# A change to a kernel

A Trainium2 kernel in raw Bass. Each change is traced through the code before it is run; then its result is given, and at the end why.

## The inputs

From the reference program:

~~~python
D_MODEL = 1024
BATCH = 1
SEQ = 512
DEPTH = 2
N_EVEN = (DEPTH + 1) // 2
N_ODD = DEPTH // 2
HEAD_DIM = 64
D_CONV_A = D_MODEL // 2
N_FOX_HEADS = (D_MODEL // 2) // HEAD_DIM
D_FOX = N_FOX_HEADS * HEAD_DIM
SHORT_CONV_WIDTH = 3
CONFORMER_CONV_WIDTH = 31
BLOCK_Q = 128
_FF_RAW = -(-8 * D_MODEL // 3)
D_FF = -(-_FF_RAW // 256) * 256
RMS_EPS = 1e-6
LN_EPS = 1e-5
OFF_GB = 0
OFF_GC = OFF_GB + D_CONV_A
OFF_XA = OFF_GC + D_CONV_A
OFF_Q = OFF_XA + D_CONV_A
OFF_K = OFF_Q + D_FOX
OFF_V = OFF_K + D_FOX
OFF_F = OFF_V + D_FOX
D_IN_EVEN = OFF_F + N_FOX_HEADS
N_A_LAYERS = DEPTH // 2
N_B_LAYERS = DEPTH - N_A_LAYERS
HG_EXPAND = 128
HG_HEADS = D_MODEL // HG_EXPAND
HG_DV = D_MODEL // HG_HEADS
HG_CHUNK = 32
ATT_HEAD_DIM = 64
ATT_Q_HEADS = D_MODEL // ATT_HEAD_DIM
ATT_KV_HEADS = 2
ATT_GROUP = ATT_Q_HEADS // ATT_KV_HEADS
WINDOW = 128
D_FF_2 = 2816
CONV_WIDTH = 3
EPS = 1e-6
F32 = jnp.float32
_drawn_inputs = setup_inputs
def setup_inputs(seed=0):
    out = dict(first_inputs(seed))
    for name, value in second_inputs(seed + 1).items():
        if name != "x":
            out[name + "_2"] = value
    return out
def setup_inputs(seed=0):
    import zlib
    import numpy as np
    out = dict(_drawn_inputs(seed))
    spreads = {}
    factors = {'b_pw1': 4.04,
     'ln_b': 4.315,
     'hg_norm_2': 6.962,
     'hg_lb_logits_2': 8.0,
     'hg_out_norm_2': 8.0,
     'kv_norm_2': 8.0,
     'attn_norm_2': 8.0,
     'attn_sinks_2': 8.0,
     'ffn_norm_2': 5.213,
     'ffn_conv_b_2': 8.0,
     'final_norm_2': 2.837}
    for name, (base, spread) in spreads.items():
        noise = np.random.default_rng([zlib.crc32(name.encode()), seed]).standard_normal(out[name].shape)
        drawn = base * np.exp(spread * noise) if base else spread * noise
        out[name] = __import__('jax').numpy.asarray(drawn.astype(out[name].dtype))
    for name, factor in factors.items():
        out[name] = (out[name] * factor).astype(out[name].dtype)
    return out
~~~

## The kernel

This version passes the check below. Parts that the changes do not touch are left out, as marked.

~~~python
from contextlib import ExitStack
import concourse.bass as bass
from concourse import mybir
F32 = mybir.dt.float32
F32R = mybir.dt.float32r
U32 = mybir.dt.uint32
ALU = mybir.AluOpType
ACT = mybir.ActivationFunctionType
AX_X = mybir.AxisListType.X
P = 128
T = 512
D = 1024
KC = D // P
TT = T // P
FF = 2816
FC = FF // P
FOX_HEADS, FOX_DIM = 8, 64
HG_HEADS = 8
SWA_HEADS, SWA_DIM, WINDOW = 16, 64, 128
SHORT_TAPS, LONG_TAPS, FFN_TAPS = 3, 31, 3
RMS_EPS, LN_EPS = 1e-6, 1e-5
LOW_ROW = 32
NEVER = -1e30
LEVELS = (1, 2, 4, 8, 16, 32, 64)
RING = 4
AHEAD = 3
# ... lines 27 to 32 stand in the diff
    ("a_q", 4), ("a_k", 4), ("a_v", 4), ("a_conv", 12), ("a_out", 8), ("a_ffn_in", 2 * FC), ("a_ffn_out", FC),
    ("b_in", 16), ("b_out", 8), ("b_ffn_in", 2 * FC), ("b_ffn_out", FC),
    ("c_fq", 16), ("c_i", 8), ("c_g", 8), ("c_out", 8), ("c_ffn_in", 2 * FC), ("c_ffn_out", FC),
    ("d_kv", 2), ("d_q", 8), ("d_out", 8), ("d_ffn_in", 2 * FC), ("d_ffn_out", FC),
)
def starts(parts):
    at, out = 0, {}
    for name, n in parts:
        out[name] = at
        at += n
    return out, at
SLOT, N_SLOTS = starts(SLOT_PARTS)
VEC_PARTS = (
# ... lines 46 to 48 left out
    ("hg_norm", KC), ("lb_logits", 2 * KC), ("hg_out_norm", 1), ("kv_norm", KC), ("attn_norm", KC),
# ... lines 50 to 53 left out
STATS = ("a_pre", "a_post", "a_fpre", "a_fpost", "b_pre", "b_post", "b_fpre", "b_fpost",
         "c_pre", "c_fpre", "d_pre", "d_fpre", "final")
DIRECT = ("b_var", "c_head")
ORDER = STATS[:5] + ("b_var",) + STATS[5:9] + ("c_head",) + STATS[9:]
SQ, _ = starts([(s, KC) for s in ORDER])
LATE = ("a_post", "a_fpost", "b_post", "b_fpost", "final")
ACC, _ = starts([(s, KC - 2 if s in LATE else KC - 1) for s in STATS])
POST, _ = starts([(s, DVE_NORMS) for s in LATE[:4]])
SUM, _ = starts([(s, 1) for s in STATS])
USED, _ = starts([(s, KC) for s in DIRECT])
RS, _ = starts([(s, HG_HEADS if s == "c_head" else 1) for s in ORDER])
# ... lines 65 to 71 stand in the diff
FULL, _ = starts([(s, 6) for s in "abcd"])
HID, _ = starts([(s, FC) for s in "abcd"])
CONVG, _ = starts([(s, 2 * FC) for s in "cd"])
def tap_order(chunks, per_slot):
    items, done, at, made = [], {}, 0, 0
# ... lines 77 to 94 left out
    while tap(KC):
        pass
    for c in PE_CHUNKS:
        last = ("slot", 2 * c + 3) if c < KC - 1 else ("gated", c)
        items.insert(items.index(last) + 4, ("low", c))
    return items, done
def build(nc, weights, vectors, squares, select_d, masks_d, x_t, out_t):
    with ExitStack() as ctx:
        def sb(name, shape, dt, where=ctx):
            return where.enter_context(nc.sbuf_tensor(name, shape, dt))
        def sem(name):
            return ctx.enter_context(nc.semaphore(name))
# ... lines 107 to 109 left out
        u_hi = sb("u_hi", [P, KC, T], F32R)
        u_lo = sb("u_lo", [P, KC, T], F32R)
        with ExitStack() as landing:
            raw = sb("raw", [P, RING, D], F32, landing)
        w_lo = sb("w_lo", [P, RING, D], F32R)
        w_hi = sb("w_hi", [P, RING, D], F32R)
        sq = sb("sq", [P, 2, T], F32)
        ut = sb("ut", [P, 2, T], F32)
        acc = sb("acc", [P, T], F32)
        rs = sb("rs", [P, T], F32)
        vec = sb("vec", [P, N_VEC], F32)
        identity = sb("identity", [P, P], F32)
        ident = identity[:, :]
# ... lines 123 to 125 left out
        rs_tok = sb("rs_tok", [P, TT], F32)
        eps = sb("eps", [P, 2], F32)
# ... lines 128 to 162 left out
        with ExitStack() as hgrn:
# ... lines 164 to 168 left out
            cf = sb("cf", [P, HG_HEADS, T], F32, hgrn)
            cv = sb("cv", [P, TT, D], F32, hgrn)
            cg = sb("cg", [P, KC, T], F32, hgrn)
            ca = sb("ca", [P, 4, T], F32, hgrn)
# ... lines 173 to 176 left out
        with ExitStack() as swa:
            dq = sb("dq", [P, KC, T], F32, swa)
            dk = sb("dk", [P, 2, T], F32, swa)
            dv = sb("dv", [P, TT, P], F32, swa)
# ... lines 181 to 189 left out
        bank = [ctx.enter_context(nc.psum_tensor(f"bank{i}", [P, T], F32)) for i in range(8)]
        STAT, TOK_STAT = bank[4], bank[5]
        raw_landed = [sem(f"raw_landed{j}") for j in range(RING)]
        hi_ready, w_ready, slot_done = sem("hi_ready"), sem("w_ready"), sem("slot_done")
        x_landed = [sem(f"x_landed{c}") for c in range(KC)]
        gain_landed, vec_landed, consts_landed, mask_landed, dist_landed = (sem(n) for n in (
            "gain_landed", "vec_landed", "consts_landed", "mask_landed", "dist_landed"))
        acc_ready, sum_full, scaled_ready, t2_ready = sem("acc_ready"), sem("sum_full"), sem("scaled_ready"), sem("t2_ready")
        wf_ready, wt_ready, zh_ready, zl_ready, dg_ready, dg_used, tap_full, tap_evac = (sem(n) for n in (
            "wf_ready", "wt_ready", "zh_ready", "zl_ready", "dg_ready", "dg_used", "tap_full", "tap_evac"))
        consts_made = sem("consts_made")
        sq_ready, sq_used, rs_ln, rs_ready = sem("sq_ready"), sem("sq_used"), sem("rs_ln"), sem("rs_ready")
        ut_ready, uh_ready, u_ready = sem("ut_ready"), sem("uh_ready"), sem("u_ready")
        made_ready, normed_0, normed, h_ready = (sem(n) for n in ("made_ready", "normed_0", "normed", "h_ready"))
        out_full = sem("out_full")
        gate_ready, ht_ready, hh_ready, hid_ready = sem("gate_ready"), sem("ht_ready"), sem("hh_ready"), sem("hid_ready")
        gconv0_ready, gconv_ready = sem("gconv0_ready"), sem("gconv_ready")
        scaled_out, y_ready, yp_ready, y_stored = (sem(n) for n in ("scaled_out", "y_ready", "yp_ready", "y_stored"))
        a_evac, f_full, f_read, f_exp, f_ln, logf, c_ready = (sem(n) for n in (
            "a_evac", "f_full", "f_read", "f_exp", "f_ln", "logf", "c_ready"))
        gc_evac, gc_ready, z_ready, sconv = sem("gc_evac"), sem("gc_ready"), sem("z_ready"), sem("sconv")
        qk_evac, qkh_ready, qkl_ready, f_evac, c_high, c_low, zeroed, rounded = (sem(n) for n in ("qk_evac", "qkh_ready", "qkl_ready", "f_evac", "c_high", "c_low", "zeroed", "rounded"))
        tok_full, tok_ln, tok_ready = sem("tok_full"), sem("tok_ln"), sem("tok_ready")
        scores_ready, max_ready, exp_ready, inv_ready, p_ready = (sem(n) for n in (
            "scores_ready", "max_ready", "exp_ready", "inv_ready", "p_ready"))
        pt_full, pt_ready, o_ready, oh_ready, ol_ready = (sem(n) for n in (
            "pt_full", "pt_ready", "o_ready", "oh_ready", "ol_ready"))
        b_evac, b_sig, bz_ready, taps, pool_taps, pool_prod, pool_bias, mean_full, mean_ready, xc_ready, yn_ready = (sem(n) for n in (
            "b_evac", "b_sig", "bz_ready", "taps", "pool_taps", "pool_prod", "pool_bias", "mean_full", "mean_ready", "xc_ready", "yn_ready"))
        lb_step, c_evac, c_sig, c_qkf, i_evac, g_evac, g_ready = (sem(n) for n in (
# ... lines 220 to 226 stand in the diff
            "dpt_full", "dpt_ready", "do_ready", "doh_ready", "dol_ready"))
        def col(name, i=0, n=1):
            return vec[:, VEC[name] + i:VEC[name] + i + n]
        def window_bank(n, e):
# ... lines 231 to 234 left out
        def pre_gain(split, c):
            name, at = {"a_pre": ("mix_pre", 0), "b_pre": ("mix_pre", KC), "c_pre": ("hg_norm", 0), "d_kv": ("kv_norm", 0),
                        "d_q": ("attn_norm", 0), "a_fpre": ("ffn_pre", 0), "b_fpre": ("ffn_pre", KC),
                        "c_fpre": ("ffn_norm_2", 0), "d_fpre": ("ffn_norm_2", KC)}[split]
            return col(name, at + c)
# ... lines 240 to 247 left out
        def ffn_full(eng, l, n):
# ... lines 249 to 251 left out
            else:
                eng.wait_ge(slot_done, SLOT[f"{l}_ffn_out"] + HALF * (half + 1))
# ... lines 254 to 256 left out
        def _(sp):
            def load(s, j, n):
                sp.dma_start(raw[:, j, :], weights[n]).then_inc(raw_landed[j], 16)
# ... lines 260 to 273 left out
            with sp.Fori(1, N_SLOTS // RING) as i:
                for j in range(RING):
                    sp.wait_ge(slot_done, RING * (i - 1) + j + 1)
                    sp.dma_start(raw[:, j, :], weights[bass.ds(RING * i + j, 1)].rearrange("o p n -> p (o n)"))\
                      .then_inc(raw_landed[j], 16)
            for n in range(N_SLOTS - N_SLOTS % RING, N_SLOTS):
                sp.wait_ge(slot_done, n - RING + 1)
# ... lines 281 to 289 left out
        def _(pool):
            def low_part(s, j):
                pool.wait_ge(hi_ready, s + 1)
                pool.tensor_tensor(w_lo[:, j, :], raw[:, j, :], w_hi[:, j, :].bitcast(F32), ALU.subtract)\
                    .then_inc(w_ready, 1)
            def low_parts(a, b):
                if b - a >= RING:
                    with pool.Fori(0, (b - a) // RING) as i:
                        for n in range(RING):
                            low_part(RING * i + a + n, (a + n) % RING)
                for s in range(b - (b - a) % RING, b):
                    low_part(s, s % RING)
            def norm_output(stat):
                pool.wait_ge(rs_ready, RS[stat] + 1)
                pool.wait_ge(made_ready, MADE[f"{stat[0]}_{'ffn' if 'f' in stat else 'mix'}"] + KC)
                for c in range(DVE_NORMS, KC):
                    pool.tensor_tensor(m[:, c, :], m[:, c, :], rs[:, :], ALU.mult).then_inc(normed, 1)
            def conv_tap(c, tap):
                w = col("w_dw", tap * KC + c).to_broadcast([P, T])
# ... lines 309 to 311 left out
                    pool.tensor_tensor(by[:, c, :], bz[:, c, 0:T], w, ALU.mult).then_inc(pool_taps, 1)
                    return
                after(pool, pool_taps, n if tap > 1 else 0)
                pool.tensor_tensor(bprod[:, :], bz[:, c, tap:tap + T], w, ALU.mult).then_inc(pool_prod, 1)
# ... lines 316 to 322 stand in the diff
            low_parts(SLOT["b_in"] + AHEAD - 1, SLOT["b_in"] + AHEAD)
            for item in POOL_ITEMS:
                if item[0] == "slot":
                    s = SLOT["b_in"] + AHEAD + item[1]
                    low_part(s, s % RING)
                elif item[0] == "tap":
                    conv_tap(item[1], item[2])
            for c in POOL_CHUNKS:
                pool.wait_ge(pool_taps, POOL_DONE[c, LONG_TAPS - 1])
                pool.tensor_tensor(by[:, c, :], by[:, c, :], col("b_dw", c).to_broadcast([P, T]), ALU.add).then_inc(pool_bias, 1)
            low_parts(SLOT["b_out"] + AHEAD, SLOT["b_ffn_in"] + AHEAD - 1)
            norm_output("b_post")
            low_parts(SLOT["b_ffn_in"] + AHEAD - 1, SLOT["c_fq"] + AHEAD - 1)
            norm_output("b_fpost")
            low_parts(SLOT["c_fq"] + AHEAD - 1, N_SLOTS)
            pool.wait_ge(rs_ready, RS["final"] + 1)
            for c in POOL_LAST:
                pool.wait_ge(scaled_out, c + 1)
                pool.tensor_tensor(m[:, c, :], m[:, c, :], rs[:, :], ALU.mult).then_inc(yp_ready, 1)
        @block.tensor
        def _(pe):
            def product(out, wh, wl, xh, xl, start, stop):
                pe.matmul(out, wh, xh, start=start, stop=False)
                pe.matmul(out, wh, xl, start=False, stop=False)
                return pe.matmul(out, wl, xh, start=False, stop=stop)
            def weight(part, j, k, n=P):
                return part[:, j, k * n:(k + 1) * n]
            def chunk(s, i, out, xh, xl, ready=None, ks=range(KC)):
                j = s % RING
                pe.wait_ge(w_ready, s + RING * i + 1)
                for k in ks:
                    if ready:
                        ready(k)
                    last = product(out, weight(w_hi, j, k), weight(w_lo, j, k), xh[:, k, :], xl[:, k, :],
                                   k == 0, k == KC - 1)
                if ks[-1] == KC - 1:
                    last.then_inc(slot_done, 1)
            def two_chunks(s, outs, xh, xl, ready, ready_hi=None):
                pe.wait_ge(w_ready, s + 2)
                for k in range(KC):
                    if k == 0 and ready_hi:
                        ready_hi()
                        for w in (w_hi, w_lo):
                            for e in range(2):
                                pe.matmul(outs[e][:, :], weight(w, (s + e) % RING, 0), xh[:, 0, :], start=w is w_hi, stop=False)
                        ready(0)
                        for e in range(2):
                            pe.matmul(outs[e][:, :], weight(w_hi, (s + e) % RING, 0), xl[:, 0, :], start=False, stop=False)
                        continue
                    ready(k)
                    for e in range(2):
                        j = (s + e) % RING
                        last = product(outs[e][:, :], weight(w_hi, j, k), weight(w_lo, j, k), xh[:, k, :], xl[:, k, :],
                                       k == 0, k == KC - 1)
                        if k == KC - 1:
                            last.then_inc(slot_done, 1)
            def token_major(s, banks, first, final, free=None):
                j = s % RING
                pe.wait_ge(w_ready, s + 1)
                for t in range(TT):
                    if free:
                        free(t)
                    for k in range(2):
                        xs = slice(t * P, (t + 1) * P)
                        kk = 2 * first + k
                        last = product(banks[t][:, :], u_hi[:, kk, xs], u_lo[:, kk, xs],
# ... lines 389 to 391 left out
            def mean_square(name):
# ... lines 393 to 400 left out
                if name in TOK:
                    for t in range(TT):
                        last = pe.matmul(TOK_STAT[:, t:t + 1], acc[:, t * P:(t + 1) * P], ones[:, 0:1], start=True, stop=True)
                    last.then_inc(tok_full, 1)
            def normed_input(name):
                return lambda k: pe.wait_ge(u_ready, SPLIT[name] + k + 1)
# ... lines 407 to 434 left out
            def feed_forward(l):
# ... lines 436 to 450 left out
                def back(half, n, i=0, first=False, final=False):
# ... lines 452 to 456 left out
                    for c in range(4):
                        for kk in range(2):
# ... lines 459 to 462 left out
                            last = product(bank[4 * (1 - half) + c][:, :], *ws, *xs, first and kk == 0, final and kk == 1)
# ... lines 464 to 485 left out
            for k in range(KC):
                wide = [w[:, k, :, :].rearrange("p r n -> p (r n)") for w in (wf_hi, wf_lo)]
                last = product(bank[4][:, :], *wide, u_hi[:, k, :], u_lo[:, k, :], k == 0, k == KC - 1)
# ... lines 489 to 504 left out
            def attend(hd, between):
                r = slice(64 * (hd % 2), 64 * (hd % 2) + 64)
                pe.wait_ge(p_ready, 4 * hd + 4)
                for kt in range(TT):
                    for qb in range(kt, TT):
                        last = pe.transpose(bank[4 + kt][:, qb * P:(qb + 1) * P], ap[:, qb, kt * P:(kt + 1) * P], ident)
# ... lines 511 to 514 left out
                for kt in range(TT):
                    pe.wait_ge(pt_ready, 4 * hd + kt + 1)
                    last = pe.matmul(bank[3][r, kt * P:T], av[:, kt, hd * FOX_DIM:(hd + 1) * FOX_DIM],
# ... lines 518 to 565 left out
            for n, c in enumerate(CONV_ORDER):
# ... lines 567 to 572 left out
                last = pe.matmul(STAT[:, :], ones[:, :], by[:, c, :], start=(n == 0), stop=(n == KC - 1))
# ... lines 574 to 615 left out
            for g in range(2):
                for lv in range(N_LEVEL):
# ... lines 618 to 620 left out
                    for e in range(4):
# ... lines 622 to 629 left out
                        for t in range(TT):
# ... lines 631 to 636 left out
                            last = pe.matmul(out, ck[:, hd, s], queries, start=True, stop=True)
                        last.then_inc(level_full, 1)
# ... lines 639 to 644 left out
                for e in range(4):
# ... lines 646 to 651 left out
                    for t in range(TT):
                        last = pe.matmul(bank[e][:, t * P:(t + 1) * P], cv[:, t, hd * P:(hd + 1) * P],
                                         ca[:, e, t * P:(t + 1) * P], start=(t == 0), stop=False, skip_group_check=True)
                    last.then_inc(pv_part, 1)
                for far in range(2):
                    for e in range(4):
# ... lines 658 to 661 left out
                        if far == 0:
                            for i in range(2):
                                last = pe.matmul(bank[4 + e][:, i * P:(i + 1) * P], ck[:, hd, 2 * i * P:(2 * i + 1) * P],
                                                 cq[:, hd, (2 * i + 1) * P:(2 * i + 2) * P], start=True, stop=True)
                        else:
                            for i in range(2):
                                last = pe.matmul(bank[4 + e][:, 2 * i * P:2 * (i + 1) * P], ck[:, hd, i * P:(i + 1) * P],
                                                 cq[:, hd, 2 * P:4 * P], start=True, stop=True)
                        last.then_inc(far_full, 1)
                    for e in range(4):
                        hd = 4 * g + e
                        pe.wait_ge(far_kept, 8 * g + 4 * far + e + 1)
                        for i in range(2):
                            if far == 0:
                                last = pe.matmul(bank[e][:, (2 * i + 1) * P:(2 * i + 2) * P],
                                                 cv[:, 2 * i, hd * P:(hd + 1) * P], ca[:, e, i * P:(i + 1) * P],
                                                 start=False, stop=False, skip_group_check=True)
                            else:
                                last = pe.matmul(bank[e][:, 2 * P:4 * P], cv[:, i, hd * P:(hd + 1) * P],
                                                 ca[:, e, 2 * i * P:2 * (i + 1) * P], start=False, stop=(i == 1),
                                                 skip_group_check=True)
# ... lines 683 to 704 stand in the diff
                for n in range(TT):
                    lo = 0 if n else P
                    if c == 1:
                        pe.wait_ge(ds_ready, 8)
                    if c >= 2:
                        pe.wait_ge(dpt_ready, 4 * (c - 1))
                    for e in range(2):
                        r = slice(64 * e, 64 * e + 64)
                        last = pe.matmul(window_bank(n, e)[:, lo:],
                                         dq[r, c, n * P:(n + 1) * P], dk[r, kv, (n - 1) * P + lo:(n + 1) * P],
                                         start=True, stop=True)
                    last.then_inc(ds_full, 1)
            def window_transpose(c):
                pe.wait_ge(ds_ready, 8 * min(c + 2, KC))
                for n in range(TT):
                    pe.wait_ge(ds_p, 8 * c + 2 * n + 2)
                    for kt in range(0 if n else 1, 2):
                        for e in range(2):
                            last = pe.transpose(bank[4 + n][:, (2 * kt + e) * P:(2 * kt + e + 1) * P],
                                                ds_[:, c % 2, n, e, kt * P:(kt + 1) * P], ident)
                    last.then_inc(dpt_full, 1)
            def window_values(c):
# ... lines 727 to 730 left out
                for n in range(TT):
                    pe.wait_ge(dpt_ready, 4 * c + n + 1)
                    for e in range(2):
                        first = 0 if n else 1
                        for kt in range(first, 2):
                            last = pe.matmul(o[64 * e:64 * e + 64, n * P:(n + 1) * P],
                                             dv[:, n - 1 + kt, 64 * kv:64 * kv + 64],
                                             dpt[:, n, (2 * kt + e) * P:(2 * kt + e + 1) * P],
# ... lines 739 to 753 stand in the diff
                if c + 1 < KC:
                    pe.wait_ge(d_q_evac, c + 2)
                    window_scores(c + 1)
                if c + 2 < KC:
# ... lines 758 to 761 left out
            def window_ready(k):
                if k in (2, 5):
                    window_transpose(KC - 2 if k == 2 else KC - 1)
                elif k in (3, 6):
# ... lines 766 to 771 left out
        def _(act):
            def log_table(n):
                act.activation(spare[:, n:n + 1], ones[:, 0:1], ACT.Ln)
            def high_part(s, i=0):
                j = s % RING
                act.wait_ge(raw_landed[j], 16 * i + 16 * (s // RING + 1))
                act.activation(w_hi[:, j, :], raw[:, j, :], ACT.Copy).then_inc(hi_ready, 1)
            def slot_over(s, i=0):
                act.wait_ge(slot_done, s + RING * i + 1)
                if s + AHEAD < N_SLOTS:
                    high_part(s + AHEAD, i)
            def square(name, c, src, bias=0.0):
                if c >= 2:
                    if name in DIRECT:
                        act.wait_ge(sq_used, USED[name] + c - 1)
                    else:
                        act.wait_ge(acc_ready, ACC[name] + max(c - 2, 1))
                act.activation(sq[:, c % 2, :], src, ACT.Square, bias=bias).then_inc(sq_ready, 1)
            def root(name, i=0, src=STAT, scale=1.0 / D, e=0, to=rs):
                n = RS[name] + i
# ... lines 792 to 802 stand in the diff
                for c in chunks:
                    act.wait_ge(x_landed[c] if resid is None else h_ready, 16 if resid is None else RESID[resid] + c + 1)
                    square(name, c, h[:, c, :])
            def scaled_input(split, resid, chunks=range(KC)):
                for c in chunks:
                    act.wait_ge(x_landed[c] if resid is None else h_ready, 16 if resid is None else RESID[resid] + c + 1)
                    act.activation(u_hi[:, c, :], h[:, c, :], ACT.Identity, scale=pre_gain(split, c)).then_inc(uh_ready, 1)
            def first_slots(s, stat):
                for n in range(3):
                    slot_over(s + n)
                root(stat)
            def high_of(name, c, dst):
                act.wait_ge(ut_ready, VALUE[name] + c + 1)
                act.activation(dst, ut[:, (VALUE[name] + c) % 2, :], ACT.Copy).then_inc(uh_ready, 1)
            def square_out(part, stat, bias=None):
                for n in range(KC):
                    act.wait_ge(slot_done, SLOT[part] + n + 1)
                    square(stat, n, bank[n % 4][:, :], bias(n) if bias else 0.0)
                    if n < KC - 1:
                        high_part(SLOT[part] + n + AHEAD)
                root(stat)
                high_part(SLOT[part] + KC - 1 + AHEAD)
            def feed_forward(l, second):
                s0, s1 = SLOT[f"{l}_ffn_in"], SLOT[f"{l}_ffn_out"]
                def pair(i, b, over=True):
# ... lines 828 to 831 left out
                    if second is not None:
# ... lines 833 to 835 left out
                        act.activation(gconv[:, b, :], ut[:, b, :], ACT.Identity, bias=one("ffn_conv_b", second * FC),
                                       scale=one("ffn_conv_w", (second * FFN_TAPS + 2) * FC)).then_inc(gconv0_ready, 1)
# ... lines 838 to 993 left out
            for n in range(16):
# ... lines 995 to 998 left out
                if n % 2:
                    act.activation(cq[:, c, :], ut[:, c % 2, :], ACT.Sigmoid).then_inc(c_sig, 1)
                else:
                    act.activation(cf[:, c, :], cf[:, c, :], ACT.Sigmoid).then_inc(c_sig, 1)
            slot_over(SLOT["c_fq"] + 15)
            def value_over(n):
                if n % 4 < 3:
                    slot_over(SLOT["c_i"] + n)
                else:
                    half = slice(512 * (n // 4), 512 * (n // 4) + 512)
                    act.wait_ge(slot_done, SLOT["c_i"] + n + 1)
                    for t in range(TT):
                        act.activation(cv[:, t, half], bank[t][:, :], ACT.Copy, scale=rs_tok[:, t:t + 1]).then_inc(i_evac, 1)
                    slot_over(SLOT["c_i"] + n)
            def gate_over(n):
                slot_over(SLOT["c_g"] + n)
                act.wait_ge(g_evac, n + 1)
                act.activation(cg[:, n, :], cg[:, n, :], ACT.Silu).then_inc(g_ready, 1)
            def head_norm(hd):
                src = bank[2 + hd % 2] if hd < 4 else bank[hd]
                act.wait_ge(sq_used, USED["c_head"] + hd + 1)
                if hd:
                    act.wait_ge(ut_ready, VALUE["c_out"] + hd)
                root("c_head", hd, src, 1.0 / P, to=rs_head)
                high_of("c_out", hd, ccat_hi[:, hd, :])
            for g in range(2):
                for lv in range(8):
                    if g and 1 <= lv <= 4:
                        square("c_head", lv - 1, cf[:, lv - 1, :])
                    (gate_over if g else value_over)(lv)
                    if g and 1 <= lv <= 4:
                        head_norm(lv - 1)
                if g:
                    log_table(8)
                for far in range(2):
                    for e in range(4):
                        w = T if far else 2 * P
# ... lines 1036 to 1048 stand in the diff
                act.wait_ge(rs_ln, RS["c_head"] + hd + 1)
                act.activation(ca[:, hd - 4, :], ca[:, hd - 4, :], ACT.Exp, scale=-0.5).then_inc(rs_ready, 1)
            for hd in last_heads:
                high_of("c_out", hd, ccat_hi[:, hd, :])
            def add_over(l):
                for n in range(KC):
                    slot_over(SLOT[f"{l}_out"] + n)
# ... lines 1056 to 1059 left out
            for half in range(2):
                way_back("c", half)
                scaled_input("d_kv", "c_ffn", range(4 * half, 4 * half + 4))
                square_h("d_pre", "c_ffn", range(4 * half, 4 * half + 4))
                last_back("c", half)
            act.dma_start(dist[:, :], squares[:, 2 * P:]).then_inc(dist_landed, 16)
            slot_over(SLOT["d_kv"])
# ... lines 1067 to 1081 stand in the diff
                act.activation(es, es, ACT.Exp).then_inc(ds_sink, 1)
                for n in range(TT):
                    lo = 0 if n else P
                    for e in range(2):
                        i, p = 2 * n + e, ds_[:, c % 2, n, e, lo:]
                        act.activation(p, p, ACT.Exp, bias=nm[:, i:i + 1], accum_out=den[:, i:i + 1]).then_inc(ds_exp, 1)
# ... lines 1088 to 1090 left out
            for c in range(KC):
                for n in range(TT):
# ... lines 1093 to 1095 left out
                    act.activation(dpt[:, n, lo:], bank[4 + n][:, lo:], ACT.Copy).then_inc(dpt_ready, 1)
# ... lines 1097 to 1101 left out
                act.activation(dcat_hi[:, c, :], bank[2 + c % 2][:, :], ACT.Copy).then_inc(doh_ready, 1)
            add_over("d")
            feed_forward("d", 1)
            for half in range(2):
# ... lines 1106 to 1109 left out
                for c in range(4 * half, 4 * half + 4):
                    act.activation(m[:, c, :], h[:, c, :], ACT.Identity, scale=col("final_norm", c)).then_inc(scaled_out, 1)
                last_back("d", half)
        @block.vector
        def _(dve):
            def split_value(name, c, make):
                if c >= 2:
                    dve.wait_ge(u_ready, SPLIT[name] + c - 1)
                make(ut[:, (VALUE[name] + c) % 2, :]).then_inc(ut_ready, 1)
            def low_of(name, c, dst, hi):
                dve.wait_ge(uh_ready, SPLIT[name] + c + 1)
                dve.wait_ge(ut_ready, VALUE[name] + c + 1)
                dve.tensor_tensor(dst, ut[:, (VALUE[name] + c) % 2, :], hi.bitcast(F32), ALU.subtract).then_inc(u_ready, 1)
            def sum_squares(name, chunks=range(1, KC)):
                for c in chunks:
                    dve.wait_ge(sq_ready, SQ[name] + c + 1)
                    if c >= 2:
                        dve.wait_ge(acc_ready, ACC[name] + c - 1)
                    dve.tensor_tensor(acc[:, :], sq[:, 0, :] if c == 1 else acc[:, :], sq[:, c % 2, :], ALU.add).then_inc(acc_ready, 1)
            def scaled_low(split, c):
                dve.wait_ge(uh_ready, SPLIT[split] + c + 1)
                dve.scalar_tensor_tensor(out=u_lo[:, c, :], in0=h[:, c, :], scalar=pre_gain(split, c), in1=u_hi[:, c, :].bitcast(F32),
                                         op0=ALU.mult, op1=ALU.subtract).then_inc(u_ready, 1)
            stat_of = {"a_mix": "a_post", "a_ffn": "a_fpost", "b_mix": "b_post", "b_ffn": "b_fpost"}
            def norm_add(made, gain, at, split, stat):
                def norm(c):
                    dve.tensor_tensor(m[:, c, :], m[:, c, :], rs[:, :], ALU.mult).then_inc(normed_0, 1)
# ... lines 1137 to 1151 left out
                sum_squares(stat)
            def keep_chunk(stat, n, src, bias=None):
                dve.wait_ge(sq_ready, SQ[stat] + n + 1)
                if bias is not None:
                    dve.tensor_scalar(m[:, n, :], src[:, :], bias, None, ALU.add).then_inc(made_ready, 1)
                else:
                    dve.tensor_copy(m[:, n, :], src[:, :]).then_inc(made_ready, 1)
                if 1 <= n < KC - 1:
                    sum_squares(stat, (n,))
            def keep_out(part, stat, bias=None):
                for n in range(KC):
                    dve.wait_ge(slot_done, SLOT[part] + n + 1)
                    keep_chunk(stat, n, bank[n % 4], bias(n) if bias else None)
            def add_out(l):
                for n in range(KC + 1):
                    if n < KC:
                        dve.wait_ge(slot_done, SLOT[f"{l}_out"] + n + 1)
# ... lines 1169 to 1171 left out
                    if n >= 2:
                        sum_squares(f"{l}_fpre", (n - 1,))
            def add_ffn(l, stat, split=None):
                for half in range(2):
                    for n in range(4 * half, 4 * half + 4):
                        src = ffn_full(dve, l, n)
# ... lines 1178 to 1186 stand in the diff
                    return t[:, j, :] if isinstance(i, int) else t[:, bass.ds(j, 1), :].rearrange("p o t -> p (o t)")
                def pair(i, b):
                    j = 2 * i + b
                    scaled = gconv if second is None else ut
                    dve.wait_ge(slot_done, s0 + 2 * j + 1)
# ... lines 1192 to 1195 left out
                    dve.tensor_tensor(scaled[:, b, :], bank[2 * b][:, :], rs[:, :], ALU.mult).then_inc(scaled_ready, 1)
                    if second is not None:
                        dve.wait_ge(gconv0_ready, HID[l] - HID["c"] + j + 1)
                        for tap in (1, 0):
# ... lines 1200 to 1204 left out
                            dve.scalar_tensor_tensor(out=gconv[:, b, back:], in0=ut[:, b, 0:T - back], scalar=w,
                                                     in1=gconv[:, b, back:], op0=ALU.mult, op1=ALU.add).then_inc(gconv_ready, 1)
                    dve.wait_ge(slot_done, s0 + 2 * j + 2)
                    dve.wait_ge(gate_ready, HID[l] + j + 1)
                    dve.tensor_tensor(ut[:, b, :], gconv[:, b, :], bank[2 * b + 1][:, :], ALU.mult).then_inc(ht_ready, 1)
                    dve.wait_ge(ht_ready, HID[l] + j + 1)
                    dve.tensor_tensor(ut[:, b, :], ut[:, b, :], rs[:, :], ALU.mult).then_inc(t2_ready, 1)
                    dve.wait_ge(t2_ready, HID[l] + j + 1)
                    hi, lo = at(hid_hi, j, i), at(hid_lo, j, i)
                    dve.tensor_scalar(hi, ut[:, b, :], 1.0, None, ALU.mult).then_inc(hh_ready, 1)
                    dve.wait_ge(hh_ready, HID[l] + j + 1)
                    dve.tensor_tensor(lo, ut[:, b, :], hi.bitcast(F32), ALU.subtract).then_inc(hid_ready, 1)
# ... lines 1217 to 1221 left out
            def keep_ffn(l, stat):
                for n in range(KC):
                    keep_chunk(stat, n, ffn_full(dve, l, n))
            dve.memset(ones[:, :], 1.0).then_inc(consts_made, 1)
            dve.memset(eps[:, 0:1], RMS_EPS)
# ... lines 1227 to 1232 stand in the diff
            dve.tensor_tensor(wf_lo[:, :, :, :], wf, wf_hi[:, :, :, :].bitcast(F32), ALU.subtract).then_inc(wf_ready, 1)
            dve.wait_ge(rs_ready, RS["a_pre"] + 1)
            def low_qk(n):
                dve.wait_ge(qkh_ready, n + 1)
                hi, lo = (aq_hi, aq_lo) if n < 4 else (ak_hi, ak_lo)
                dve.tensor_tensor(lo[:, n % 4, :], ut[:, n % 2, :], hi[:, n % 4, :].bitcast(F32), ALU.subtract).then_inc(qkl_ready, 1)
            for n in range(8):
                dve.wait_ge(slot_done, n + 1)
                if n >= 2:
                    dve.wait_ge(qkl_ready, n - 1)
                dve.scalar_tensor_tensor(out=ut[:, n % 2, :], in0=bank[n % 4][:, :], scalar=FOX_DIM ** -0.5 if n < 4 else 1.0,
                                         in1=rs[:, :], op0=ALU.mult, op1=ALU.mult).then_inc(qk_evac, 1)
# ... lines 1245 to 1247 left out
            f8 = slice(0, FOX_HEADS)
            dve.wait_ge(f_full, 1)
            dve.tensor_tensor(ap[f8, 0, :], bank[4][f8, :], rs[f8, :], ALU.mult).then_inc(f_evac, 1)
# ... lines 1251 to 1255 left out
            dve.scalar_tensor_tensor(out=ap[f8, 2, :], in0=ap[f8, 0, :], scalar=0.0, in1=ap[f8, 1, :],
                                     op0=ALU.min, op1=ALU.subtract).then_inc(logf, 1)
# ... lines 1258 to 1262 left out
            dve.tensor_tensor(ac2[LOW_ROW:LOW_ROW + FOX_HEADS, :], ac[:, :], ac2[f8, :].bitcast(F32), ALU.subtract).then_inc(c_low, 1)
            nmax, rsum, rinv = small[:, 0:8], small[:, 8:16], small[:, 48:56]
            for hd in range(FOX_HEADS):
# ... lines 1266 to 1277 left out
                for n in range(hd * 12 // 8, (hd + 1) * 12 // 8):
                    c, kind = n // 3, n % 3
                    dve.wait_ge(slot_done, SLOT["a_conv"] + n + 1)
# ... lines 1281 to 1378 left out
            for n in range(17):
# ... lines 1380 to 1390 left out
                if n % 2:
# ... lines 1392 to 1394 left out
                    dve.tensor_scalar(ck[:, c, :], cf[:, c, :], -1.0, 1.0, ALU.mult, ALU.add).then_inc(c_qkf, 1)
# ... lines 1396 to 1400 left out
            def keep_level(g, lv, e):
                dve.wait_ge(level_full, 4 * (8 * g + lv) + e + 1)
                if g and lv == 0:
                    dve.wait_ge(co_full, e + 1)
# ... lines 1405 to 1409 left out
                else:
# ... lines 1411 to 1413 left out
                    kept = ca[:, e, :].rearrange("p (t b two s) -> p t b two s", t=TT, two=2, s=mm)[:, :, :, 1, :]
# ... lines 1415 to 1418 left out
            def products(level, hd, e):
                if level == 0:
                    return cf[:, hd, :]
                return (ct1 if level % 2 else ct2)[:, e, 0:T >> level]
            def decay(g, lv, e):
                hd = 4 * g + e
                if lv == 1:
                    dve.tensor_tensor(cq[:, hd, :], cq[:, hd, :], cf[:, hd, :], ALU.mult).then_inc(upd, 1)
# ... lines 1427 to 1435 left out
                dve.tensor_tensor(q, q, even, ALU.mult).then_inc(upd, 1)
                dve.tensor_tensor(k, k, odd, ALU.mult).then_inc(upd, 1)
                dve.tensor_tensor(products(lv - 1, hd, e), prod[:, :, 0], prod[:, :, 1], ALU.mult).then_inc(upd, 1)
            def gate_evac(n):
# ... lines 1440 to 1449 stand in the diff
                    dst, cg[:, hd, :], rs_head[:, :] if hd < 4 else ca[:, hd - 4, :], ALU.mult))
            def head_low(hd):
                low_of("c_out", hd, ccat_lo[:, hd, :], ccat_hi[:, hd, :])
            for g in range(2):
                for lv in range(1, 9):
                    for e in range(4):
                        keep_level(g, lv - 1, e)
                        decay(g, lv, e)
                    if g:
                        if 3 <= lv <= 6:
                            head_low(lv - 3)
# ... lines 1461 to 1471 stand in the diff
            add_out("c")
            feed_forward("c", 0)
            add_ffn("c", "d_pre", "d_kv")
# ... lines 1475 to 1481 stand in the diff
                                         in1=rs[:, :], op0=ALU.mult, op1=ALU.mult).then_inc(d_q_evac, 1)
            query_evac(0)
            query_evac(1)
            dve.wait_ge(dist_landed, 16)
            def pairs_of(x):
                return x.rearrange("p (n e) -> p n e", e=2)
            def window_max(c):
                top, nm, _, es = window_small(c)
                sink2 = col("sinks", 2 * c, 2).unsqueeze(1).to_broadcast([P, TT, 2])
# ... lines 1491 to 1507 left out
                dve.tensor_tensor(pairs_of(es), sink2, pairs_of(top), ALU.subtract).then_inc(ds_nm, 1)
            def window_probs(c):
                _, _, den, es = window_small(c)
# ... lines 1511 to 1544 left out
    before = 0 if lv <= 1 else 4 + 12 * (lv - 2)
# ... lines 1546 to 1593 left out
    for hd in range(FOX_HEADS):
# ... lines 1595 to 1611 left out
~~~

## The check

Each version is built for the chip and then run in the instruction-level simulator with its race detector on. The run must end, and the outputs must be finite and agree with the reference within bounds. A version can fail by a data race, a semaphore race, a deadlock, NaN or inf, wrong values, a read of memory that it has not written, or a refusal by the build. The simulator fills memory that was never written with NaN and refuses most reads of bytes that still belong to an earlier tile. The race detector takes semaphore waits and drains, with what follows from them, as order. Queue order serves between TensorE's matmuls and transposes, except in the row-tile case below; on another engine it does not order a compute instruction's write after an earlier compute instruction's read, whatever the distance. It also counts as data races, when nothing orders them, two engines on one PSUM bank and 32-partition quadrant, reads included; two matmuls from different row tiles of one tiling mode into one bank and quadrant; and two Pool instructions in which different Q7 cores both read or both write the same 16 partitions, the cores being counted from each operand's start partition. A wait on an engine's compute instruction covers its earlier compute instructions. Most reads of SBUF or PSUM bytes last written under another tensor's name are refused, padding included.

## Change 1, to the kernel above

~~~diff
--- before.py
+++ after.py
@@ -27,6 +27,7 @@
 HALF = FC // 2
 DVE_CHUNKS, POOL_CHUNKS, PE_CHUNKS = (0, 2, 3, 4, 5), (1,), (6, 7)
 DVE_LAST, POOL_LAST = (0, 1, 3, 4, 6), (2, 5, 7)
+DVE_SLOTS = 2
 DVE_NORMS = 2
 CONV_ORDER = (0, 2, 3, 4, 6, 1, 7, 5)
 SLOT_PARTS = (
@@ -65,7 +66,7 @@
 SPLITS = ("a_pre", "a_gate", "a_fpre", "b_pre", "b_ln", "b_fpre", "c_pre", "c_out", "c_fpre", "d_kv", "d_q", "d_fpre")
 SPLIT, _ = starts([(s, 4 if s == "a_gate" else KC) for s in SPLITS])
 VALUE, _ = starts([("a_gate", 4), ("b_ln", KC), ("c_out", KC)])
-TOK, _ = starts([(s, 1) for s in ("a_pre", "c_pre", "d_pre")])
+TOK, _ = starts([(s, 1) for s in ("a_pre", "c_pre")])
 RESID, _ = starts([(s, KC) for s in ("a_mix", "a_ffn", "b_mix", "b_ffn", "c_mix", "c_ffn", "d_mix", "d_ffn")])
 NORMED, _ = starts([(s, KC - DVE_NORMS) for s in ("a_mix", "a_ffn", "b_mix", "b_ffn")])
 MADE, _ = starts([(s, KC) for s in ("a_mix", "a_ffn", "b_mix", "b_ffn")])
@@ -220,7 +221,7 @@
             "lb_step", "c_evac", "c_sig", "c_qkf", "i_evac", "g_evac", "g_ready"))
         level_full, level_kept, upd, pv_part, far_full, far_kept, co_full, co_evac, cg_mul = (sem(n) for n in (
             "level_full", "level_kept", "upd", "pv_part", "far_full", "far_kept", "co_full", "co_evac", "cg_mul"))
-        d_k_evac, d_kv_ready, d_q_evac = sem("d_k_evac"), sem("d_kv_ready"), sem("d_q_evac")
+        d_kv_evac, d_vt_full, d_kv_ready, d_q_evac = (sem(n) for n in ("d_kv_evac", "d_vt_full", "d_kv_ready", "d_q_evac"))
         ds_full, ds_ready, ds_max, ds_m, ds_nm, ds_exp, ds_sink, ds_den, ds_p = (sem(n) for n in (
             "ds_full", "ds_ready", "ds_max", "ds_m", "ds_nm", "ds_exp", "ds_sink", "ds_den", "ds_p"))
         dpt_full, dpt_ready, do_ready, doh_ready, dol_ready = (sem(n) for n in (
@@ -316,7 +317,8 @@
                 pool.wait_ge(pool_prod, n - POOL_CHUNKS.index(c))
                 pool.wait_ge(pool_taps, n)
                 pool.tensor_tensor(by[:, c, :], by[:, c, :], bprod[:, :], ALU.add).then_inc(pool_taps, 1)
-            low_parts(0, SLOT["a_ffn_in"] + AHEAD - 1)
+            pool.wait_ge(w_ready, DVE_SLOTS)
+            low_parts(DVE_SLOTS, SLOT["a_ffn_in"] + AHEAD - 1)
             norm_output("a_post")
             low_parts(SLOT["a_ffn_in"] + AHEAD - 1, SLOT["b_in"] + AHEAD - 1)
             norm_output("a_fpost")
@@ -683,22 +685,14 @@
                         last.then_inc(pv_part if far == 0 else co_full, 1)
             def heads_ready(k):
                 if k == 0:
-                    pe.wait_ge(co_evac, 6)
+                    pe.wait_ge(cg_mul, 6)
                 if 1 <= k <= 4:
                     head_square(3 + k)
                 pe.wait_ge(u_ready, SPLIT["c_out"] + k + 1)
             out_chunks("c_out", ccat_hi, ccat_lo, added("c_mix"), heads_ready)
             feed_forward("c")
             pe.wait_ge(h_ready, RESID["c_ffn"] + 6)
-            chunk(SLOT["d_kv"], 0, bank[0][:, :], u_hi, u_lo, normed_input("d_kv"))
-            jv = (SLOT["d_kv"] + 1) % RING
-            pe.wait_ge(w_ready, SLOT["d_kv"] + 2)
-            for t in range(TT):
-                for k in range(KC):
-                    ts = slice(t * P, (t + 1) * P)
-                    last = product(bank[1][:, ts], u_hi[:, k, ts], u_lo[:, k, ts], weight(w_hi, jv, k), weight(w_lo, jv, k),
-                                   k == 0, k == KC - 1)
-            last.then_inc(slot_done, 1)
+            two_chunks(SLOT["d_kv"], bank[0:2], u_hi, u_lo, normed_input("d_kv"))
             mean_square("d_pre")
             def window_scores(c):
                 kv = c // 4
@@ -739,15 +733,15 @@
                                              start=(kt == first), stop=(kt == 1))
                 last.then_inc(do_ready, 1)
             def query_slot(n, ks):
-                if ks[0]:
-                    pass
-                elif n < 4:
-                    pe.wait_ge(d_kv_ready, 4 + TT)
-                else:
+                if n >= 4 and not ks[0]:
                     pe.wait_ge(d_q_evac, n - 1)
                 chunk(SLOT["d_q"] + n, 0, bank[n % 2][:, :], u_hi, u_lo, ks=ks)
             two_chunks(SLOT["d_q"], bank[2:4], u_hi, u_lo, normed_input("d_q"), high_input("d_q"))
-            pe.wait_ge(d_kv_ready, 4 + TT)
+            pe.wait_ge(d_kv_evac, 2)
+            for t in range(TT):
+                last = pe.transpose(bank[0][:, t * P:(t + 1) * P], ut[:, 1, t * P:(t + 1) * P], ident)
+            last.then_inc(d_vt_full, 1)
+            pe.wait_ge(d_kv_ready, 5)
             pe.wait_ge(d_q_evac, 1)
             window_scores(0)
             for c in range(KC):
@@ -792,11 +786,12 @@
                 if name in SUM:
                     act.wait_ge(sum_full, SUM[name] + 1)
                 act.activation(to[:, :], src[:, :], ACT.Ln, bias=eps[:, e:e + 1], scale=scale).then_inc(rs_ln, 1)
+                if name in TOK:
+                    act.wait_ge(tok_full, TOK[name] + 1)
+                    act.activation(rs_tok[:, :], TOK_STAT[:, 0:TT], ACT.Ln, bias=eps[:, e:e + 1], scale=scale).then_inc(tok_ln, 1)
                 act.wait_ge(rs_ln, n + 1)
                 act.activation(to[:, :], to[:, :], ACT.Exp, scale=-0.5).then_inc(rs_ready, 1)
                 if name in TOK:
-                    act.wait_ge(tok_full, TOK[name] + 1)
-                    act.activation(rs_tok[:, :], TOK_STAT[:, 0:TT], ACT.Ln, bias=eps[:, e:e + 1], scale=scale).then_inc(tok_ln, 1)
                     act.wait_ge(tok_ln, TOK[name] + 1)
                     act.activation(rs_tok[:, :], rs_tok[:, :], ACT.Exp, scale=-0.5).then_inc(tok_ready, 1)
             def square_h(name, resid, chunks=range(KC)):
@@ -1036,13 +1031,13 @@
                         act.wait_ge(far_full, 8 * g + 4 * far + e + 1)
                         act.wait_ge(pv_part, 8 * g + 4 * far + e + 1)
                         act.activation(ca[:, e, 0:w], bank[4 + e][:, 0:w], ACT.Copy).then_inc(far_kept, 1)
-                for e in range(4):
-                    act.wait_ge(co_full, 4 * g + e + 1)
-                    act.activation(cf[:, 4 * g + e, :], bank[e][:, :], ACT.Copy).then_inc(co_evac, 1)
+                for e in range(4 if g == 0 else 0):
+                    act.wait_ge(co_full, e + 1)
+                    act.activation(cf[:, e, :], bank[e][:, :], ACT.Copy).then_inc(co_evac, 1)
             last_heads = range(4, HG_HEADS)
             for hd in last_heads:
-                act.wait_ge(co_evac, hd + 1)
-                square("c_head", hd, cf[:, hd, :])
+                act.wait_ge(co_full, hd + 1)
+                square("c_head", hd, bank[hd - 4][:, :])
                 act.wait_ge(sq_used, USED["c_head"] + hd + 1)
                 act.activation(ca[:, hd - 4, :], bank[hd][:, :], ACT.Ln, bias=eps[:, 0:1], scale=1.0 / P).then_inc(rs_ln, 1)
             for hd in last_heads:
@@ -1067,15 +1062,13 @@
             slot_over(SLOT["d_kv"] + 1)
             scaled_input("d_q", "c_ffn")
             root("d_pre")
-            act.wait_ge(d_k_evac, 1)
+            act.wait_ge(d_kv_evac, 1)
             for kv in range(2):
                 for half in range(2):
                     act.activation(dk[64 * half:64 * half + 64, kv, :], ut[64 * kv:64 * kv + 64, 0, :], ACT.Copy)\
                        .then_inc(d_kv_ready, 1)
-            act.wait_ge(tok_ready, TOK["d_pre"] + 1)
-            for t in range(TT):
-                act.activation(dv[:, t, :], bank[1][:, t * P:(t + 1) * P], ACT.Copy, scale=rs_tok[:, t:t + 1])\
-                   .then_inc(d_kv_ready, 1)
+            act.wait_ge(d_vt_full, 1)
+            act.activation(dv[:, :, :], bank[0][:, :].rearrange("p (t n) -> p t n", t=TT), ACT.Copy).then_inc(d_kv_ready, 1)
             def window_exp(c):
                 _, nm, den, es = window_small(c)
                 act.wait_ge(ds_nm, 2 * c + 2)
@@ -1178,9 +1171,11 @@
                         dve.tensor_tensor(h[:, n, :], h[:, n, :], src[:, :], ALU.add).then_inc(h_ready, 1)
                         if split and n % 4:
                             scaled_low(split, n - 1)
+                        elif not split and n >= 2:
+                            sum_squares(stat, (n - 1,))
                     if split:
                         scaled_low(split, 4 * half + 3)
-                    sum_squares(stat, range(max(4 * half, 1), 4 * half + (3 if half and stat in LATE else 4)))
+                        sum_squares(stat, range(max(4 * half, 1), 4 * half + 4))
             def feed_forward(l, second):
                 s0 = SLOT[f"{l}_ffn_in"]
                 def at(t, j, i):
@@ -1227,6 +1222,9 @@
             dve.memset(eps[:, 1:2], LN_EPS).then_inc(consts_made, 1)
             dve.memset(az[:, 0:SHORT_TAPS - 1], 0.0)
             for c in range(KC):
+                if c < DVE_SLOTS:
+                    dve.wait_ge(hi_ready, c + 1)
+                    dve.tensor_tensor(w_lo[:, c, :], raw[:, c, :], w_hi[:, c, :].bitcast(F32), ALU.subtract).then_inc(w_ready, 1)
                 scaled_low("a_pre", c)
             sum_squares("a_pre")
             dve.wait_ge(wf_ready, 1)
@@ -1440,10 +1438,17 @@
                 dve.wait_ge(slot_done, SLOT["c_g"] + n + 1)
                 dve.tensor_tensor(cg[:, n, :], bank[n % 2][:, :], rs[:, :], ALU.mult).then_inc(g_evac, 1)
             def head_value(hd):
-                dve.wait_ge(co_evac, hd + 1)
+                if hd < 4:
+                    dve.wait_ge(co_evac, hd + 1)
+                    src = cf[:, hd, :]
+                else:
+                    dve.wait_ge(co_full, hd + 1)
+                    dve.wait_ge(sq_ready, SQ["c_head"] + hd + 1)
+                    src = bank[hd - 4][:, :]
                 dve.wait_ge(g_ready, hd + 1)
-                dve.scalar_tensor_tensor(out=cg[:, hd, :], in0=cf[:, hd, :], scalar=col("hg_out_norm"), in1=cg[:, hd, :],
+                dve.scalar_tensor_tensor(out=cg[:, hd, :], in0=src, scalar=col("hg_out_norm"), in1=cg[:, hd, :],
                                          op0=ALU.mult, op1=ALU.mult).then_inc(cg_mul, 1)
+            def head_norm(hd):
                 dve.wait_ge(cg_mul, hd + 1)
                 dve.wait_ge(rs_ready, RS["c_head"] + hd + 1)
                 split_value("c_out", hd, lambda dst: dve.tensor_tensor(
@@ -1461,11 +1466,14 @@
                         gate_evac(lv - 1)
                         if 2 <= lv <= 5:
                             head_value(lv - 2)
+                            head_norm(lv - 2)
                 for e in range(4):
                     dve.wait_ge(far_full, 8 * g + e + 1)
                     decay(g, 9, e)
             for hd in range(4, HG_HEADS):
                 head_value(hd)
+            for hd in range(4, HG_HEADS):
+                head_norm(hd)
                 if hd > 4:
                     head_low(hd - 1)
             head_low(HG_HEADS - 1)
@@ -1475,7 +1483,8 @@
             for c in range(KC):
                 scaled_low("d_q", c)
             dve.wait_ge(rs_ready, RS["d_pre"] + 1)
-            dve.tensor_tensor(ut[:, 0, :], bank[0][:, :], rs[:, :], ALU.mult).then_inc(d_k_evac, 1)
+            for i in range(2):
+                dve.tensor_tensor(ut[:, i, :], bank[i][:, :], rs[:, :], ALU.mult).then_inc(d_kv_evac, 1)
             def query_evac(n):
                 dve.wait_ge(slot_done, SLOT["d_q"] + n + 1)
                 dve.scalar_tensor_tensor(out=dq[:, n, :], in0=bank[2 + n if n < 2 else n % 2][:, :], scalar=SWA_DIM ** -0.5,
~~~

### Trace

1. Hunks in order.
- Constant `DVE_SLOTS = 2`.
- `TOK` loses `d_pre`.
- Semaphore `d_k_evac` becomes `d_kv_evac` plus `d_vt_full`.
- Pool waits `w_ready >= 2`, then starts low parts at slot 2.
- `heads_ready(0)` waits `cg_mul` 6 instead of `co_evac` 6. `d_kv` becomes one `two_chunks` into banks 0 and 1.
- `query_slot` loses a wait. A transpose of `ut[:, 1]` into bank 0 raises `d_vt_full`.
- `root`: the token Ln moves before the Exp.
- ACT `co_evac` copies remain only for g = 0. `square("c_head", hd, ...)` for heads 4 to 7 reads `bank[hd - 4]`.
- `dv` comes from bank 0 in one copy.
- `add_ffn` interleaves `sum_squares` when there is no split.
- DVE makes `w_lo` slots 0 and 1.
- `head_value` is split from `head_norm`, and heads 4 to 7 read PSUM after `sq_ready`.
- DVE evacuates both `d_kv` banks into `ut`.

2. Slots 0 and 1. DVE runs `dve.wait_ge(hi_ready, c + 1)` and then subtracts into `w_lo[:, c, :]`. `raw` sits in the closed `landing` stack, so `w_lo` may share its bytes. The subtraction is elementwise at the same index, and `high_part` read `raw` before raising `hi_ready`. Does the reload of `raw[:, 0, :]` overtake DVE? SP waits `slot_done`, which follows PE's `w_ready` wait, so it does not. Two engines now raise `w_ready`, but `pool.wait_ge(w_ready, DVE_SLOTS)` puts both DVE increments before any Pool increment. `low_parts(2, b)` visits `4*i + 2 + n` in ring place `(2 + n) % 4`: slots 2, 3, 4, 5 in places 2, 3, 0, 1, which is right. The remainder starts at `b - (b-2)%4`, also right. For slot 4, Pool needs `hi_ready >= 5`, which follows `slot_over(1)`, hence `slot_done >= 2`, so PE has read `w_lo` slot 0. The position of ACT's first `high_part` calls is in left-out lines.

3. `TOK`. `a_pre` stays 0 and `c_pre` stays 1. In `root`, ACT waits `tok_full` before the Exp of `rs`. Can PE need that Exp first? The printed `mean_square` part issues the four `TOK_STAT` matmuls with no wait among them and then raises `tok_full`. The left-out lines come before them. `tok_ln` still precedes the token Exp, so nothing printed closes a loop.

4. HGRN tail, group g = 1. Values entering it: `USED["b_var"] = 0` and `USED["c_head"] = 8`. Heads 0 to 3 are complete after lv 2 to 5 on DVE, so `cg_mul` = 4, `sq_used` = 8 + 4 = 12 and `sq_ready` = SQ + 4. PE raises `co_full` for heads 4 to 7 on its final far products, giving 8.

5. ACT, head 4. `act.wait_ge(co_full, 5)` passes. `square` has c = 4, and `act.wait_ge(sq_used, USED[name] + c - 1)` is 11, which passes. It squares `bank[0]`, and `sq_ready` becomes SQ + 5. The next line, `act.wait_ge(sq_used, USED["c_head"] + hd + 1)`, asks for 13. That count needs head 4's square summed by PE.

6. Who sums head 4? In `heads_ready`: `if 1 <= k <= 4: head_square(3 + k)`. Head 4 is at k = 1. The body of `head_square` is left out, but the passing ACT code uses `sq_used` as one count per summed head, and the four calls at k = 1 to 4 cover heads 4 to 7 exactly. Could it have run earlier? Its input is written only after `co_full` 5, which PE raises at the end of the far phase. The printed code after that phase goes straight to `out_chunks` with `heads_ready`.

7. PE. `two_chunks` calls `ready(k)` in rising k, in the `ready_hi` form too (`ready(0)`, then `continue`, then `ready(1)`), and `chunk` follows `ks` in order. So `heads_ready(0)` comes first and runs `pe.wait_ge(cg_mul, 6)`. `cg_mul` is raised once per `head_value`, so 6 means that `head_value(5)` has finished.

8. DVE. `head_value(4)`: `co_full` 5, `sq_ready` SQ + 5 and `g_ready` 5 are all met, so `cg_mul` = 5. `head_value(5)` runs `dve.wait_ge(sq_ready, SQ["c_head"] + hd + 1)` = SQ + 6. Only ACT's `square("c_head", 5, ...)` gives that. In ACT's loop this square comes after the wait for `sq_used` 13 of step 5.

9. Does the cycle close? ACT at head 4 needs `sq_used` 13 from PE's `head_square(4)` at k = 1. PE at k = 0 needs `cg_mul` 6 from DVE's `head_value(5)`. DVE needs `sq_ready` SQ + 6 from ACT's square of head 5, behind ACT's own wait. The Trainium skill's PSUM page explains why these waits are wanted: two engines on one bank and quadrant collide, reads included. They still form a loop. The old code escaped it because ACT made all the `co_evac` copies of group 1 before this loop, so `co_evac` 6 depended on no sum of squares. Another source of `cg_mul` would break the cycle, but `head_value` is its only printed raiser.

10. Could the count be off by one, so that 5 suffices? The wait is literally 6. Heads 0 to 3 give 4 and head 4 gives 5. Nothing is timing dependent: each engine executes its own waits in program order.

11. Bank order before the stop. ACT's square of bank 0 precedes DVE's read of it through `sq_ready`. ACT's later Ln reads bank 4, which is a different bank. PE has not written bank 0 again. No race shows ahead of the stop.

12. Later places, briefly. In `d_kv`, DVE puts both rows in `ut` and raises `d_kv_evac` to 2. PE waits for 2 before transposing into bank 0, which DVE has then read. ACT reads bank 0 after `d_vt_full`, giving `d_kv_ready` = 5, and PE waits for 5 before its scores. `bank[0][:, :].rearrange(...)` and `dv[:, :, :]` are both `[128, 4, 128]`. In `add_ffn`, final sums for chunks 1 to 6 are made at n = 2 to 7, which matches `KC - 2` counts for a `LATE` name. These hold, but come after the stop.

13. Weighing. The slot hand-over, the token root and the `d_kv` path close on the printed lines. The wait of `heads_ready(0)` on `cg_mul` 6 closes a three-engine cycle on every schedule. It leaves ACT at `sq_used` 13, PE at `cg_mul` 6 and DVE at `sq_ready` SQ + 6. The forecast is a deadlock in the output part of layer c.

Verdict before the run: it deadlocks (chance of passing: 3 in 100).

### Result

The version deadlocked.

~~~text
DeadlockException: Deadlock detected!
simulate(): machine quiescent with 7 timeline(s) still parked — deadlock:
  Core 0: ACT waits for PE, PE waits for DVE, DVE waits for ACT.
  The program has branches, so an instruction said to be still to come may never run.
  Core 0: ACT is stuck at I-9969 (Activation, kernel.py:1042): sq_used (Sem134) is 12 and must be >= 13. PE I-5711 (Matmult, kernel.py:615) would add 1, but comes 8 instructions after I-5702, where PE is stuck; 3 more instructions would add to it.
  Core 0: PE is stuck at I-5702 (EventSemaphore, just before kernel.py:347): cg_mul (Sem213) is 5 and must be >= 6. DVE I-12773 (TensorScalarPtr, kernel.py:1449) would add 1, but comes 1 instruction after I-12772, where DVE is stuck; 2 more instructions would add to it.
  Core 0: DVE is stuck at I-12772 (EventSemaphore, just before kernel.py:1449): sq_ready (Sem133) is 85 and must be >= 86. ACT I-9972 (Activation, kernel.py:783) would add 1, but comes 2 instructions after I-9969, where ACT is stuck; 34 more instructions would add to it.
  Core 0: PL is stuck at I-481 (TensorTensor, kernel.py:294): hi_ready (Sem104) is 223 and must be >= 224. ACT I-10003 (Activation, kernel.py:772) would add 1, but comes 20 instructions after I-9969, where ACT is stuck; 66 more instructions would add to it.
  Core 0: SP is stuck at I-13681 (FusedRegOps, just before kernel.py:278): slot_done (Sem106) is 220 and must be >= 221. PE I-5766 (Matmult, kernel.py:349) would add 1, but comes 53 instructions after I-5702, where PE is stuck; 69 more instructions would add to it.
~~~

## Trying a fix

Step 9 found this fault: ACT holds at `sq_used` 12 of 13, PE at `cg_mul` 5 of 6, DVE at `sq_ready` 85 of 86. A repair must let PE sum head 4 before `pe.wait_ge(cg_mul, 6)`, which still guards banks 0 and 1.

~~~diff
--- before.py
+++ after.py
@@ -685,8 +685,8 @@
                         last.then_inc(pv_part if far == 0 else co_full, 1)
             def heads_ready(k):
+                if k < 4:
+                    head_square(4 + k)
                 if k == 0:
                     pe.wait_ge(cg_mul, 6)
-                if 1 <= k <= 4:
-                    head_square(3 + k)
                 pe.wait_ge(u_ready, SPLIT["c_out"] + k + 1)
             out_chunks("c_out", ccat_hi, ccat_lo, added("c_mix"), heads_ready)
~~~

`head_square(4)` gives `sq_used` 13 first, so ACT can square head 5, DVE reaches `cg_mul` 6 and PE goes on. Heads 5 to 7 follow at k = 1 to 3, before the `u_ready` wait that needs head 4's norm. Bank 4 is already free: PE waited for all `far_kept` counts of the second far pass. The left-out body of `head_square` and the `d_kv` path, not yet reached, are the remaining risk. Chance of passing: 86 in 100.

The patched version passed the check.

The run confirms that the ring is gone and that the left-out `head_square` may run at k = 0; it tested no hunk alone, and the patched version was not run on a chip. The patch cures the fault. PE now calls `head_square` for heads 4 to 7 one step of k earlier. "A repair must let PE sum head 4 before" is too strong: ACT's loop could square head 5 before its first `sq_used` wait. That `cg_mul` "still guards banks 0 and 1" rests on the left-out `out_chunks`.

## Why change 1 failed

The deciding rule comes from code and message: a wait cannot be met when the increment it needs depends, through other engines, on an instruction queued behind that wait. Before the change, ACT's four `co_evac` copies of group 1 met PE's wait ahead of the loop over the last heads. A chip would hang too: each engine runs its own stream, and the Trainium skill's page on debugging hangs names unsatisfiable semaphore waits as a cause.

The trace in hindsight. The forecast of a deadlock was right, and steps 5 to 9 decided it. `SQ["c_head"]` is 80, so the trace's `SQ + 5` and `SQ + 6` match the message. Step 4's `USED["c_head"] = 8` and its state after heads 0 to 3 hold. Step 9's sentence that `co_evac` 6 in the old code "depended on no sum of squares" is true only of heads 4 to 7: ACT's `head_norm` calls for heads 0 to 3, which wait on `sq_used`, come before those copies. Step 6 rested on the left-out body of `head_square`; the message confirms that a PE matmul shortly past the stuck wait would raise `sq_used`. Step 2 left ACT's first `high_part` calls open, and step 3 the left-out lines of `mean_square`; the failing run got past both, and the patched version keeps both hunks. Step 12's later places were not reached in the failing run; the patched version ran them and passed.

To carry over. When a wait is moved to another semaphore or count, list what each engine must issue before that count is reached, and check that none of it sits behind a wait that needs an instruction queued after the moved wait.
